# A change to a kernel

A Trainium2 kernel in Tile for eight cores. Each change is traced through the code before it is run; then its result is given, and at the end why.

## The inputs

From the reference program:

~~~python
D_MODEL = 1024
BATCH = 1
SEQ = 1024
DEPTH = 1
CONV_WIDTH = D_MODEL // 2
RWKV_WIDTH = D_MODEL - CONV_WIDTH
RWKV_HEAD = 64
RWKV_HEADS = RWKV_WIDTH // RWKV_HEAD
CONV_K = 31
DECAY_LORA = 64
A_LORA = 64
GATE_LORA = 160
D_FF = 2816
FFN_CONV_K = 3
N_RWKV_IN = 3 * RWKV_WIDTH + DECAY_LORA + A_LORA + GATE_LORA
N_IN = 2 * CONV_WIDTH + N_RWKV_IN
RWKV_SPLITS = (RWKV_WIDTH, 2 * RWKV_WIDTH, 3 * RWKV_WIDTH,
               3 * RWKV_WIDTH + DECAY_LORA, 3 * RWKV_WIDTH + DECAY_LORA + A_LORA)
RMS_EPS = 1e-6
LN_EPS = 1e-5
LNX_EPS = 64e-5
kernel_name = 'hymba_conformer_rwkv7_convffn_adaln'
~~~

The reference program's inputs, by name, type and shape, before any split over the cores:

~~~text
x: bfloat16 [1, 1024, 1024]
c: bfloat16 [1, 1024]
ada_w: bfloat16 [1, 1024, 6144]
ada_b: bfloat16 [1, 6144]
mix_pre_g: bfloat16 [1, 1024]
mix_post_g: bfloat16 [1, 1024]
w_in: bfloat16 [1, 1024, 2848]
conv_dw_w: bfloat16 [1, 31, 512]
conv_dw_b: bfloat16 [1, 512]
conv_ln_g: bfloat16 [1, 512]
conv_ln_b: bfloat16 [1, 512]
rwkv_mu: bfloat16 [1, 1824]
w0: bfloat16 [1, 512]
w2: bfloat16 [1, 64, 512]
a0: bfloat16 [1, 512]
a2: bfloat16 [1, 64, 512]
g2: bfloat16 [1, 160, 512]
k_k: bfloat16 [1, 512]
k_a: bfloat16 [1, 512]
r_k: bfloat16 [1, 8, 64]
lnx_g: bfloat16 [1, 512]
lnx_b: bfloat16 [1, 512]
w_out: bfloat16 [1, 1024, 1024]
ffn_pre_g: bfloat16 [1, 1024]
ffn_post_g: bfloat16 [1, 1024]
w_up: bfloat16 [1, 1024, 5632]
ffn_dw_w: bfloat16 [1, 3, 5632]
ffn_dw_b: bfloat16 [1, 5632]
w_down: bfloat16 [1, 2816, 1024]
~~~

## The kernel

This version passes the check below. Parts that the changes do not touch are left out, as marked.

~~~python
import numpy as np
import ml_dtypes
import concourse.tile as tile
import concourse.bass as bass
from concourse import mybir
from concourse.libnrt import PhysicalAddress
from concourse.replica_groups import get_dma_mask_from_physical, logical_to_physical_core_id
BF = mybir.dt.bfloat16
F32 = mybir.dt.float32
AF = mybir.ActivationFunctionType
OP = mybir.AluOpType
A8 = ("core_a", "core_b", "hbm")
GROUP = [list(range(8))]
NT = 22
HALF = 11
LOG2 = 0.6931471805599453
def input_shard_spec():
    return {"ada_w": (None, A8, None), "c": (None, A8)}
def _consts():
    p = np.arange(128)
    s = p % 64
    t = np.arange(64)
    ident = np.eye(128)
    bones = (p[:, None] // 64 == p[None, :] // 64).astype(np.float64)
    strict = s[:, None] < t[None, :]
    incl = s[:, None] <= t[None, :]
    blk = (s[:, None] // 8) == (t[None, :] // 8)
    g1 = np.concatenate([-1.0 * (strict & blk), -1.0 * incl], axis=1)
    g2 = np.concatenate([1.0 * strict, 1.0 * incl], axis=1)
    low = t[None, :] < s[:, None]
    md = -1.0 * (low & blk)
    mo = -1.0 * (low & ~blk)
    ist = (s[:, None] == t[None, :]) * 1.0
    ones = np.ones((128, 128))
    return np.concatenate([ident, bones, g1, g2, md, mo, ist, ones], axis=1).astype(ml_dtypes.bfloat16)
def kernel(tc, ins, outs):
    nc = tc.nc
    out = outs[0]
    V, S, G, T = nc.vector, nc.scalar, nc.gpsimd, nc.tensor
    NOSYNC = mybir.DependencyInfo(mybir.DependencyClass.NoSync, mybir.DependencyReason.DATA)
    after = {}
    class Ordered:
        def __init__(self, eng, key):
            self.eng, self.key = eng, key
        def __getattr__(self, name):
            f = getattr(self.eng, name)
            def call(*a, **kw):
                r = f(*a, **kw)
                if self.key in after:
                    tc.add_manual_dep(r.ins, after[self.key].ins.name, NOSYNC, reason="order")
                return r
            return call
    V, T, S = Ordered(V, "V"), Ordered(T, "T"), Ordered(S, "S")
    SYNC = mybir.DependencyInfo(mybir.DependencyClass.Sync, mybir.DependencyReason.DATA)
    const_np = _consts()
    const_d = nc.inline_tensor(const_np, name="kconst")
    flag_d = nc.inline_tensor(np.tile(np.array([[0, 1, 1, 1, 1, 1, 1, 1]], np.float32), (128, 1)), name="kflag")
    S.preload_act_table_set("natural_log_exp_and_others")
    big = tc.sbuf_pool(name="big", bufs=1)
# ... lines 60 to 62 left out
    PSB = {"A": 2, "Y": 2, "U": 1, "B": 3}
    def PS(shape=(128, 512), dt=F32, tag="A"):
        return ps_p.tile(list(shape), dt, tag=tag, bufs=PSB[tag], name="ps_" + tag)
    def mm(o, l, r, start=True, stop=True, **kw):
        return T.matmul(o, lhsT=l, rhs=r, start=start, stop=stop, **kw)
    def bc(ap, n):
        return ap.unsqueeze(2).broadcast_to([ap.shape[0], ap.shape[1], n])
    cst = big_p.tile([128, const_np.shape[1]], BF, name="cst")
    ident = cst[:, 0:128]
    bones = cst[:, 128:256]
    mG1 = cst[:, 256:384]
    mG2 = cst[:, 384:512]
    mD = cst[:, 512:576]
    mO = cst[:, 576:640]
    ist = cst[:, 640:704]
    ones = cst[:, 704:832]
    colA = big_p.tile([128, 128], F32, name="colA")
    colE = big_p.tile([128, 64], F32, name="colE")
    colC = big_p.tile([128, 136], F32, name="colC")
    colD = big_p.tile([128, 64], F32, name="colD")
    xT = big_p.tile([128, 8, 128], BF, name="xT")
    modR = big_p.tile([128, 32], F32, name="modR")
    wout = big_p.tile([128, 8, 1024], BF, tag="wout", name="wout")
    uyT = big_p.tile([128, 8, 128], BF, name="uyT")
    win = big_p.tile([128, 8, 2848], BF, tag="regA", name="win")
    ada_r = big_p.tile([128, 8, 2, 512], BF, tag="regB", name="ada_r")
    diag = big_p.tile([128, 4, 31, 128], BF, tag="regC", name="diag")
# ... lines 90 to 93 left out
    def t1k(shape=(128, 512), dt=BF):
        cnt[0] += 1
        return w.tile(list(shape), dt, tag="t1k", bufs=7, name=f"t1k_{cnt[0]}")
    def t2k(shape=(128, 512), dt=F32):
        cnt[0] += 1
        return w.tile(list(shape), dt, tag="t2k", bufs=6, name=f"t2k_{cnt[0]}")
# ... lines 100 to 102 left out
    ccol = w.tile([128, 1], BF, name="ccol")
    nc.sync.dma_start(out=ccol[:], in_=ins["c"][0, :].rearrange("(p o) -> p o", o=1))
    nc.sync.dma_start(out=ada[:, 0:2048], in_=ins["ada_w"][0, :, 0:2048])
    xo = t2k((128, 1024), BF)
# ... lines 107 to 110 left out
    flagt = w.tile([128, 8], F32, name="flagt")
    nc.scalar.dma_start(out=flagt[:], in_=flag_d[:, :])
    rA = w.tile([128, 128], BF, name="rA")
    rE = w.tile([64, 128], BF, name="rE")
    rB = w.tile([128, 128], BF, name="rB")
    rC = w.tile([128, 128], BF, name="rC")
    rD = w.tile([64, 128], BF, name="rD")
# ... lines 118 to 120 left out
    def rows(ap):
        return ap.rearrange("(r c) -> r c", c=128)
    small = []
    rowpos = {}
    def load_rows(t, tl, pos, name, n, src):
        rowpos[name] = (t, pos)
        small.append((tl[pos:pos + n, :], src))
        return pos + n
# ... lines 129 to 133 left out
    w2a2 = w.tile([128, 512], BF, name="w2a2")
    w0a0 = w.tile([1, 2, 512], BF, name="w0a0")
# ... lines 136 to 147 left out
    g2a = w.tile([128, 512], BF, name="g2a")
    g2b = w.tile([32, 512], BF, name="g2b")
# ... lines 150 to 155 left out
    small.append((rD[48:56, :], rows(ins["ffn_post_g"][0])))
    def cA(name, i=0):
        return cAr(name, 1, i)
    def cAr(name, n, i=0):
        t, q = rowpos[name]
        return (colA if t == "A" else colE)[:, q + i:q + i + n]
    def do_small(n):
        for _ in range(n):
            if small:
                o, i = small.pop(0)
                nc.sync.dma_start(out=o, in_=i)
    wv = ins["w_in"][0].rearrange("(k p) n -> p k n", p=128)
    bulk = []
    def crit():
        return tc.high_priority(offset=4000)
    def bulk_dma(o, i, depth=3):
        d = nc.sync.dma_start(out=o, in_=i)
        if len(bulk) >= depth:
            tc.add_manual_dep(d.ins, bulk[-depth].ins.name, SYNC, reason="pace")
        if bulk:
            tc.add_manual_dep(d.ins, bulk[-1].ins.name, NOSYNC, reason="order")
        bulk.append(d)
        return d
    RW = 1024
    EARLY = 2
    do_small(4)
    for lo, hi in ((RW + 1536, RW + 1824), (RW + 512, RW + 768), (RW + 768, RW + 1024),
                   (RW + 1024, RW + 1280), (RW + 1280, RW + 1536), (RW + 0, RW + 256), (RW + 256, RW + 512)):
        bulk_dma(win[:, :, lo:hi], wv[:, :, lo:hi])
        do_small(4)
    for lo in (0, 512, 256, 768):
# ... lines 187 to 196 left out
    def load_up(t0, n, tag, hold=None, a0=0, a1=99, tl=None):
        if tl is None:
            tl = big_p.tile([128, 8, 2, n * 128], BF, tag=tag, name=f"wup{t0}")
        for a in range(a0, min(a1, n), 2):
            b = min(a + 2, n)
            for gv in range(2):
                base = gv * 2816 + t0 * 128
                d = bulk_dma(tl[:, :, gv, a * 128:b * 128], wuv[:, :, base + a * 128:base + b * 128])
                if hold is not None and a == a0:
                    tc.add_manual_dep(d.ins, hold.ins.name, SYNC, reason="hold")
        for i in range(n):
            wup[t0 + i] = (tl, i)
        return tl
    ev1 = w.tile([128, 8, 16], F32, name="ev1")
    ev2 = w.tile([128, 8, 32], F32, name="ev2")
    mnR = w.tile([128, 8, 128], BF, name="mnR")
    stR = w.tile([128, 8, 64], BF, name="stR")
    cctx = tc.collective(replica_groups=GROUP, shared_outs=[ev1[:], ev2[:], mnR[:], stR[:]], sems=4)
    cc = cctx.__enter__()
    epsc = w.tile([128, 4], F32, name="epsc")
# ... lines 217 to 220 left out
    mhalf = w.tile([128, 1], F32, name="mhalf")
    V.memset(mhalf[:], -0.5)
    eps6 = big_p.tile([128, 1], F32, name="eps6")
    V.memset(eps6[:], 1e-6)
    def sigmoid_steps(dst, src, tmp, post_bias=None):
        S.activation(tmp, src, AF.Exp, scale=-1.0)
        S.activation(tmp, tmp, AF.Ln, bias=1.0)
        if post_bias is None:
            return S.activation(dst, tmp, AF.Exp, scale=-1.0)
        return S.activation(dst, tmp, AF.Exp, scale=-1.0, bias=post_bias)
    cf = w.tile([128, 4], F32, name="cf")
    V.tensor_scalar(cf[:, 0:1], ccol[:], -40.0, None, OP.max)
    sigmoid_steps(cf[:, 1:2], cf[:, 0:1], cf[:, 2:3])
    csb = w.tile([128, 1], BF, name="csb")
# ... lines 235 to 238 left out
    mine1 = w.tile([128, 16], F32, name="mine1")
    V.tensor_copy(mine1[:], pm[:])
    cc.remote_dma_broadcast_einops(ev1[:], mine1[:], remote_sem=cc.sems[0], repeat="R p f -> S p R f")
    cc.wait_inc(cc.sems[0], 16, acquire=[ev1[:]])
    def cols(dst, src, n, on_act=False):
        pt = PS((128, 128), BF)
        T.transpose(pt[:, 0:n], src[0:n, :], ident[0:n, 0:n])
        if on_act:
            S.activation(dst[:, 0:n], pt[:, 0:n], AF.Copy)
        else:
            V.tensor_copy(dst[:, 0:n], pt[:, 0:n])
    def keep_warm(src, n):
        pw_ = PS()
        for _ in range(n):
            mm(pw_[:], ones, src)
    keep_warm(cst[:, 0:512], 4)
    cols(colA, rA, 128)
    keep_warm(cst[:, 0:512], 1)
    ss = w.tile([128, 4], F32, name="ss")
    rst = w.tile([128, 4], F32, name="rst")
    flag = w.tile([128, 1], F32, name="flag")
    V.tensor_copy(flag[:], flagt[:, bass.ds(pid_v, 1)])
    sq_junk = t2k((128, 1024), BF)
    S.activation(sq_junk[:], xo[:], AF.Square, accum_out=ss[:, 0:1])
    sq_junk2 = t2k((128, 1024), BF)
    V.tensor_tensor_reduce(sq_junk2[0:32, :], xh[:], xh[:], 1.0, 0.0, OP.mult, OP.add, ss[0:32, 1:2])
    S.activation(rst[:, 0:1], ss[:, 0:1], AF.Ln, scale=1.0 / 1024, bias=epsc[:, 0:1])
    S.activation(rst[:, 2:3], rst[:, 0:1], AF.Exp, scale=-0.5)
    S.activation(rst[0:32, 1:2], ss[0:32, 1:2], AF.Ln, scale=1.0 / 1024, bias=epsc[0:32, 0:1])
    S.activation(rst[0:32, 3:4], rst[0:32, 1:2], AF.Exp, scale=-0.5)
    xn = t2k((128, 1024), BF)
    V.tensor_scalar(xn[:], xo[:], rst[:, 2:3], None, OP.mult)
    xnh = t2k((32, 1024), BF)
    V.tensor_scalar(xnh[:], xh[:], rst[0:32, 3:4], flag[0:32, :], OP.mult, OP.mult)
    ptn = [PS((128, 4, 128), BF, tag="Y") for _ in range(2)]
    for k in range(8):
        T.transpose(ptn[k % 2][:, k // 2, :], xn[:, k * 128:(k + 1) * 128], ident)
    pth = PS((128, 8, 32), BF)
    for k in range(8):
        T.transpose(pth[:, k, :], xnh[:, k * 128:(k + 1) * 128], ident[0:32, 0:32])
    colB = w.tile([128, 128], BF, name="colB")
    cols(colB, rB, 124, True)
    keep_warm(xn[:, 0:512], 3)
    modM = w.tile([128, 16], F32, name="modM")
    s1 = w.tile([128, 8], F32, name="s1")
    shf = w.tile([128, 8], F32, name="shf")
    hT = w.tile([128, 8, 160], BF, name="hT")
    hh = t1k((128, 8, 32))
    with crit():
        V.tensor_reduce(modM[:], ev1[:].rearrange("p r f -> p f r"), mybir.AxisListType.X, OP.add)
        V.tensor_tensor(modM[:], modM[:], cAr("ada_b", 16), OP.add)
        V.scalar_tensor_tensor(s1[:], modM[:, 8:16], 1.0, cAr("mix_pre_g", 8), OP.add, OP.mult)
        for k in range(8):
            if k % 2:
                S.activation(hT[:, k, 32:160], ptn[k % 2][:, k // 2, :], AF.Identity, scale=s1[:, k:k + 1], bias=modM[:, k:k + 1])
            else:
                V.tensor_scalar(hT[:, k, 32:160], ptn[k % 2][:, k // 2, :], s1[:, k:k + 1], modM[:, k:k + 1], OP.mult, OP.add)
        V.tensor_scalar(shf[:], modM[:, 0:8], flag[:], None, OP.mult)
        V.tensor_tensor(hh[:], pth[:], bc(s1[:], 32), OP.mult)
        V.tensor_tensor(hT[:, :, 0:32], hh[:], bc(shf[:], 32), OP.add)
    omu = w.tile([128, 15], F32, name="omu")
    V.tensor_scalar(omu[:], cAr("mu", 15), -1.0, 1.0, OP.mult, OP.add)
    def mkdiag(j):
        for a, b in ((0, 8), (8, 16), (16, 24), (24, 31)):
            G.tensor_tensor(diag[:, j, a:b, :], ident.unsqueeze(1).broadcast_to([128, b - a, 128]),
                            bc(colB[:, 0:124].rearrange("p (k j) -> p k j", j=4)[:, a:b, j], 128), OP.mult)
    for j in range(3):
        mkdiag(j)
    def proj(po, c0, m):
        for k in range(8):
            mm(po, win[:, k, c0:c0 + m], hT[:, k, :], start=(k == 0), stop=(k == 7))
    def shift(dst, po, mi, m=128):
        tmp = w.tile([128, 128], F32, tag="sht", bufs=3, name="sht")
        S.activation(tmp[0:m, :], po[0:m, 32:160], AF.Identity, scale=omu[0:m, mi:mi + 1])
        V.scalar_tensor_tensor(dst, po[0:m, 31:159], cA("mu", mi)[0:m, :], tmp[0:m, :], OP.mult, OP.add)
    rs = w.tile([128, 4, 128], BF, name="rs")
    ks = w.tile([128, 4, 128], BF, name="ks")
    vs = w.tile([128, 4, 128], BF, name="vs")
    def rkv_p(c0, h2, tag="A"):
        pp = PS((128, 2, 160), tag=tag)
        for i in range(2):
            proj(pp[:, i, :], c0 + (h2 * 2 + i) * 128, 128)
        return pp
    def rkv_s(pp, dst, m0, h2):
        for i in range(2):
            j = h2 * 2 + i
            shift(dst[:, j, :], pp[:, i, :], m0 + j)
    def rkv(dst, c0, m0, h2, tag="A"):
        rkv_s(rkv_p(c0, h2, tag), dst, m0, h2)
    uT = w.tile([128, 4, 160], BF, name="uT")
    pconv = PS((128, 4, 128), tag="Y")
    def u_proj_p(j, tag="A"):
        pu = PS((128, 2, 160), tag=tag)
        proj(pu[:, 0, :], j * 128, 128)
        proj(pu[:, 1, :], 512 + j * 128, 128)
        return pu
    def u_proj_s(j, pu):
        ug = w.tile([128, 160], F32, tag="ugt", bufs=3, name="ug")
        V.tensor_scalar(ug[:], pu[:, 1, :], -40.0, None, OP.max)
        us = w.tile([128, 160], F32, tag="ugt", bufs=3, name="us")
        sigmoid_steps(us[:], ug[:], ug[:])
        V.tensor_tensor(uT[:, j, :], pu[:, 0, :], us[:], OP.mult)
    uc = w.tile([128, 4, 128], BF, name="uc")
    def conv(j, q):
        for kk in range(8 * q, min(8 * q + 8, 31)):
            mm(pconv[:, j, :], diag[:, j, kk, :], uT[:, j, 2 + kk:2 + kk + 128], start=(kk == 0), stop=(kk == 30))
        if q == 3:
            S.activation(uc[:, j, :], pconv[:, j, :], AF.Identity, bias=cA("conv_dw_b", j))
    pl = PS((128, 3, 160))
    lor = t1k((128, 128), F32)
# ... lines 349 to 355 left out
    scm = w.tile([128, 512], BF, name="scm")
    V.memset(scm[:], 1.0)
    V.memset(scm[:].rearrange("p (a b) -> p a b", b=64)[:, :, 0:1], 0.0)
    Eex = w.tile([128, 8, 65], BF, name="Eex")
    V.memset(Eex[:, :, 0:1], 1.0)
    Einv = w.tile([128, 4, 128], BF, name="Einv")
    Pend = w.tile([128, 8], F32, name="Pend")
# ... lines 363 to 366 left out
    at = w.tile([128, 4, 128], BF, tag="at", bufs=1, name="at")
    kkn = t1k((128, 4, 128))
    bb = t1k((128, 4, 128))
    gd0 = w.tile([128, 128], F32, name="gd0")
    gd1 = w.tile([128, 128], F32, name="gd1")
    QR = [w.tile([128, 8, 64], BF, name=f"QR{q}") for q in range(2)]
    Bc = w.tile([128, 8, 64], BF, name="Bc")
    km = w.tile([128, 4, 128], BF, tag="km", bufs=1, name="km")
    k2 = w.tile([128, 4, 128], BF, name="k2")
    Kc = w.tile([128, 8, 64], BF, name="Kc")
    Bh = w.tile([128, 8, 64], BF, name="Bh")
    Kh = w.tile([128, 8, 64], BF, name="Kh")
    vc = w.tile([128, 4, 128], BF, tag="vc", bufs=1, name="vc")
    DiagP = w.tile([128, 8, 64], BF, name="DiagP")
    def v8(t):
        return t[:].rearrange("p a (c i) -> p (a c) i", c=2)
    with crit():
        proj(pl[:, 0, :], RW + 1536, 128)
        proj(pl[:, 1, :], RW + 1664, 128)
        proj(pl[0:32, 2, :], RW + 1792, 32)
        shift(lor[:], pl[:, 0, :], 12)
        V.tensor_scalar(tn[0:64, :], lor[0:64, :], 2.0, -40.0, OP.mult, OP.max)
        sigmoid_steps(tn2[0:64, :], tn[0:64, :], tn[0:64, :])
        V.tensor_scalar(lorb[0:64, :], tn2[0:64, :], 2.0, -1.0, OP.mult, OP.add)
        V.tensor_copy(lorb[64:128, :], lor[64:128, :])
        rkv(ks, RW + 512, 4, 0, "B")
        shift(gd0[:], pl[:, 1, :], 13)
        shift(gd1[0:32, :], pl[0:32, 2, :], 14, 32)
        rkv(ks, RW + 512, 4, 1, "B")
        cols(colE, rE, 64)
        pw = PS((128, 4, 128))
        for j in range(4):
            mm(pw[:, j, :], w0a0[0:1, 0, j * 128:(j + 1) * 128], ones[0:1, :], start=True, stop=False)
            mm(pw[:, j, :], w2a2[0:64, j * 128:(j + 1) * 128], lorb[0:64, :], start=False, stop=True)
        V.tensor_scalar(zw[:], pw[:], -40.0, None, OP.max)
        sigmoid_steps(zw[:], zw[:], zw[:], post_bias=mhalf[:])
        pa = PS((128, 4, 128))
        for j in range(4):
            mm(pa[:, j, :], w0a0[0:1, 1, j * 128:(j + 1) * 128], ones[0:1, :], start=True, stop=False)
            mm(pa[:, j, :], w2a2[64:128, j * 128:(j + 1) * 128], lorb[64:128, :], start=False, stop=True)
        V.tensor_scalar(za[:], pa[:], -40.0, None, OP.max)
        V.tensor_tensor_scan(cum[:], scm[:], zw[:].rearrange("p a b -> p (a b)"), 0.0, OP.mult, OP.add)
        for j in range(4):
            V.tensor_scalar(kx[:, j, :], ks[:, j, :], cA("k_k", j), None, OP.mult)
        V.tensor_tensor(sqk[:], kx[:], kx[:], OP.mult)
        S.activation(za[:], za[:], AF.Exp, scale=-1.0)
        S.activation(za[:], za[:], AF.Ln, bias=1.0)
        S.activation(at[:], za[:], AF.Exp, scale=-1.0)
        S.activation(Eex[:, :, 1:65], cum8, AF.Exp, scale=-1.0)
        S.activation(Einv[:].rearrange("p a b -> p (a b)"), cum[:], AF.Exp)
    with crit():
        psq = PS(tag="B")
        mm(psq[:], bones, sqk[:].rearrange("p a b -> p (a b)"))
        V.tensor_scalar(inv[:], psq[:], 1e-24, 2.0 ** 32, OP.max, OP.mult)
        S.activation(inv[:], inv[:], AF.Ln)
        inv_done = S.activation(invb[:].rearrange("p a b -> p (a b)"), inv[:], AF.Exp, scale=-0.5, bias=epsc[:, 3:4])
        V.tensor_tensor(kkn[:], kx[:], invb[:], OP.mult)
        V.tensor_tensor(bb[:], at[:], kkn[:], OP.mult)
        V.tensor_tensor(QR[0][:], v8(kkn), Eex[:, :, 0:64], OP.mult)
        Bc_done = V.tensor_tensor(Bc[:], v8(bb), v8(Einv), OP.mult)
    after["S"] = inv_done
    pvs = [rkv_p(RW + 1024, h2, "Y") for h2 in range(2)]
    pus = [u_proj_p(j) for j in range(2)]
    after["V"] = Bc_done
    oka = w.tile([128, 4], F32, name="oka")
    with crit():
        V.tensor_scalar(oka[:], cAr("k_a", 4), -1.0, 1.0, OP.mult, OP.add)
    S.activation(Pend[:].unsqueeze(2), cum8[:, :, 63:64], AF.Exp, scale=-1.0)
    with crit():
        G.tensor_tensor(Bh[:], Bc[:], bc(Pend[:], 64), OP.mult)
        G.tensor_tensor(DiagP[:], ist.unsqueeze(1).broadcast_to([128, 8, 64]), bc(Pend[:], 64), OP.mult)
    HC = [(h, c) for h in range(8) for c in range(2)]
    def ro(h):
        return slice(64 * (h % 2), 64 * (h % 2) + 64)
    def co(c):
        return slice(64 * c, 64 * c + 64)
    def mb(m, n=4):
        return m.unsqueeze(1).broadcast_to([128, n, m.shape[1]])
    def tile2(name, shape=(128, 4, 64), tag=None):
        return [w.tile(list(shape), BF, tag=f"{tag or name}_{e}", bufs=1, name=f"{name}_{e}") for e in range(2)]
    def half(tag="A", dt=F32):
        return PS((128, 4, 64), dt, tag=tag)
    Dm, Om, DT = tile2("Dm"), tile2("Om"), tile2("DT")
    RB, KQ, RK = tile2("RB"), tile2("KQ"), tile2("RK")
    P0T = tile2("P0T")
    pAs = []
    with crit():
        for e in range(2):
            pA = PS((128, 2, 4, 64), tag="B")
            for j in range(4):
                for c in range(2):
                    mm(pA[co(c), 0, j, :], Bc[ro(e), 2 * j + c, :], QR[0][ro(e), 2 * j + c, :])
                    pA_mm = mm(pA[co(c), 1, j, :], QR[0][ro(e), 2 * j + c, :], Bc[ro(e), 2 * j + c, :])
            V.tensor_tensor(DT[e][:], pA[:, 0, :, :], mb(mG1[:, 0:64]), OP.mult)
            V.tensor_tensor(Dm[e][:], pA[:, 1, :, :], mb(mD), OP.mult)
            V.tensor_tensor(P0T[e][:], DT[e][:], mb(ist), OP.add)
            pAs.append(pA)
        for e in range(2):
            V.tensor_tensor(Om[e][:], pAs[e][:, 1, :, :], mb(mO), OP.mult)
        for h2 in range(2):
            rkv_s(pvs[h2], vs, 8, h2)
    def f_m0():
        pm2 = PS((128, 32), tag="Y")
        for j in range(32):
            mm(pm2[:, j:j + 1], ada[:, 2048 + j * 128:2048 + (j + 1) * 128], csb[:])
        mine2 = w.tile([128, 32], F32, name="mine2")
        V.tensor_copy(mine2[:], pm2[:])
        cc.remote_dma_broadcast_einops(ev2[:], mine2[:], remote_sem=cc.sems[3], repeat="R p f -> S p R f")
        cc.wait_inc(cc.sems[3], 16, acquire=[ev2[:]])
    after["T"] = pA_mm
    f_m0()
    load_up(0, 4, "regB")
    for j in range(2):
        u_proj_s(j, pus[j])
    for j in range(2, 4):
        u_proj_s(j, u_proj_p(j))
    mkdiag(3)
    rkv(rs, RW, 0, 0)
    rkv(rs, RW, 0, 1)
    after.clear()
    regA = load_up(4, 11, "regA", a1=EARLY)
    RHS = w.tile([128, 8, 128], BF, tag="m2k", bufs=3, name="RHS")
    Vt = w.tile([128, 8, 64], BF, name="Vt")
    Bn = w.tile([128, 8, 64], BF, name="Bn")
    Kn = w.tile([128, 8, 64], BF, name="Kn")
    def tok_major(dst, src_of, scale=None, eng="s"):
        pt = PS((128, 4, 128), BF, tag="U")
        for j in range(4):
            T.transpose(pt[:, j, :], src_of(j), ident)
        i = pt[:].rearrange("p j (e k) -> p (j e) k", e=2)
        if scale is not None:
            S.activation(dst, i, AF.Copy, scale=scale)
        elif eng == "s":
            S.activation(dst, i, AF.Copy)
        else:
            V.tensor_copy(dst, i)
    def masked(dst, src, q, mk):
        for e in range(2):
            pg = half()
            for j in range(4):
                for c in range(2):
                    mm(pg[co(c), j, :], src[ro(e), 2 * j + c, :], QR[q][ro(e), 2 * j + c, :])
            S.activation(dst[e][:], pg[:], AF.Copy)
            G.tensor_tensor(dst[e][:], dst[e][:], mb(mk), OP.mult)
    def f_k2():
        for j in range(4):
            S.activation(km[:, j, :], at[:, j, :], AF.Identity, scale=cA("k_a", j), bias=oka[:, j:j + 1])
    def f_k3():
        V.tensor_tensor(k2[:], km[:], ks[:], OP.mult)
        V.tensor_tensor(Kc[:], v8(k2), v8(Einv), OP.mult)
        G.tensor_tensor(Kh[:], Kc[:], bc(Pend[:], 64), OP.mult)
    def f_v():
        pvm = PS(tag="U")
        mm(pvm[:], bones, vs[:].rearrange("p a b -> p (a b)"))
        V.scalar_tensor_tensor(vc[:].rearrange("p a b -> p (a b)"), pvm[:], -1.0 / 64,
                               vs[:].rearrange("p a b -> p (a b)"), OP.mult, OP.add)
        tok_major(Vt[:], lambda j: vc[:, j, :])
    def f_kq():
        for e in range(2):
            pg = half("U")
            for j in range(4):
                for c in range(2):
                    mm(pg[co(c), j, :], Kc[ro(e), 2 * j + c, :], QR[0][ro(e), 2 * j + c, :])
            V.tensor_tensor(KQ[e][:], pg[:], mb(mG2[:, 0:64]), OP.mult)
    def f_q():
        tok_major(RHS[:, :, 0:64], lambda j: QR[0][:, 2 * j:2 * j + 2, :].rearrange("p a b -> p (a b)"))
    def f_r():
        V.tensor_tensor(QR[1][:], v8(rs), Eex[:, :, 1:65], OP.mult)
        masked(RB, Bc, 1, mG1[:, 64:128])
    def f_rk():
        masked(RK, Kc, 1, mG2[:, 64:128])
    def f_bn():
        tok_major(Bn[:], lambda j: Bh[:, 2 * j:2 * j + 2, :].rearrange("p a b -> p (a b)"), scale=-1.0)
        tok_major(Kn[:], lambda j: Kh[:, 2 * j:2 * j + 2, :].rearrange("p a b -> p (a b)"))
    def f_kv():
        pkv = PS((128, 8, 64), tag="U")
        for h, c in HC:
            mm(pkv[co(c), h, :], KQ[h % 2][co(c), h // 2, :], Vt[co(c), h, :])
        S.activation(RHS[:, :, 64:128], pkv[:], AF.Copy)
    gs0 = t1k((128, 128))
    gs1 = t1k((128, 128))
    gg = w.tile([128, 4, 128], BF, name="gg")
    rk = w.tile([128, 4, 128], BF, tag="km", bufs=1, name="rk")
    brk = w.tile([128, 4, 128], BF, name="brk")
    A1 = w.tile([128, 4, 128], BF, tag="at", bufs=1, name="A1")
    A2 = w.tile([128, 4, 128], BF, tag="vc", bufs=1, name="A2")
    def f_g1():
        V.tensor_scalar(gd0[:], gd0[:], -40.0, None, OP.max)
        sigmoid_steps(gs0[:], gd0[:], gd0[:])
        V.tensor_scalar(gd1[0:32, :], gd1[0:32, :], -40.0, None, OP.max)
        sigmoid_steps(gs1[0:32, :], gd1[0:32, :], gd1[0:32, :])
    def f_g2():
        pgt = PS((128, 4, 128))
        for j in range(4):
            mm(pgt[:, j, :], g2a[:, j * 128:(j + 1) * 128], gs0[:], start=True, stop=False)
            mm(pgt[:, j, :], g2b[:, j * 128:(j + 1) * 128], gs1[0:32, :], start=False, stop=True)
        S.activation(gg[:], pgt[:], AF.Copy)
    def f_b1():
        V.tensor_tensor(rk[:], rs[:], k2[:], OP.mult)
        for j in range(4):
            V.tensor_scalar(brk[:, j, :], bones, cA("r_k", j), None, OP.mult)
    def f_b2():
        pb = PS((128, 4, 128))
        for j in range(4):
            mm(pb[:, j, :], brk[:, j, :], rk[:, j, :])
        V.tensor_tensor(A2[:], pb[:], vs[:], OP.mult)
    def f_b3():
        for j in range(4):
            V.scalar_tensor_tensor(A2[:, j, :], A2[:, j, :], cA("lnx_b", j), gg[:, j, :], OP.add, OP.mult)
    def f_b4():
        for j in range(4):
            S.activation(A1[:, j, :], gg[:, j, :], AF.Copy, scale=cA("lnx_g", j))
    mub = t1k((128, 128), F32)
    ud = w.tile([128, 4, 128], BF, name="ud")
# ... lines 581 to 583 left out
    ulc = t2k((128, 4, 128))
    def cv4(j):
        return [lambda q=q: conv(j, q) for q in range(4)]
    def f_c1():
        pmu = PS((128, 128))
        for j in range(4):
            mm(pmu[:], ones, uc[:, j, :], start=(j == 0), stop=(j == 3))
        S.activation(mub[:], pmu[:], AF.Copy, scale=1.0 / 512)
    def f_c2():
        V.tensor_tensor(ud[:], uc[:], mub[:].unsqueeze(1).broadcast_to([128, 4, 128]), OP.subtract)
    def f_c3():
        V.tensor_tensor(usq[:], ud[:], ud[:], OP.mult)
        pvr = PS((128, 128))
        for j in range(4):
            mm(pvr[:], ones, usq[:, j, :], start=(j == 0), stop=(j == 3))
        S.activation(ur[:], pvr[:], AF.Ln, scale=1.0 / 512, bias=epsc[:, 1:2])
        S.activation(ur[:], ur[:], AF.Exp, scale=-0.5)
    def f_c4():
        V.tensor_tensor(ul[:], ud[:], ur[:].unsqueeze(1).broadcast_to([128, 4, 128]), OP.mult)
    def f_c5():
        for j in range(4):
            S.activation(ul[:, j, :], ul[:, j, :], AF.Identity, scale=cA("conv_ln_g", j), bias=cA("conv_ln_b", j))
    def f_c6():
        V.tensor_scalar(ulc[:], ul[:], -40.0, None, OP.max)
        sigmoid_steps(ulc[:], ulc[:], ulc[:])
    def f_c7():
        V.tensor_tensor(uyT[:, 0:4, :], ul[:], ulc[:], OP.mult)
    gtg = big_p.tile([128, 8], F32, name="gtg")
    s2 = big_p.tile([128, 8], F32, name="s2")
    gfc = big_p.tile([128, 8], F32, name="gfc")
    shB = big_p.tile([128, 8, 128], BF, name="shB")
    gfr = big_p.tile([128, 1024], BF, name="gfr")
    dgs = t2k((128, 8, 128), BF)
    def f_m1():
        cols(colC, rC, 128)
        ptD = PS((128, 64), BF)
        T.transpose(ptD[:, 0:64], rD[0:64, :], ident[0:64, 0:64])
        V.tensor_copy(colD[:], ptD[:])
        V.tensor_copy(colC[:, 128:132], colD[:, 0:4])
    def f_m2():
        V.tensor_reduce(modR[:], ev2[:].rearrange("p r f -> p f r"), mybir.AxisListType.X, OP.add)
        V.tensor_tensor(modR[:], modR[:], cAr("ada_b", 32, 16), OP.add)
        V.tensor_tensor(gtg[:], modR[:, 0:8], cAr("mix_post_g", 8), OP.mult)
        V.scalar_tensor_tensor(s2[:], modR[:, 16:24], 1.0, cAr("ffn_pre_g", 8), OP.add, OP.mult)
        V.tensor_tensor(gfc[:], modR[:, 24:32], colD[:, 48:56], OP.mult)
        G.tensor_copy(shB[:], bc(modR[:, 8:16], 128))
        G.tensor_tensor(dgs[:], mb(ident, 8), bc(gfc[:], 128), OP.mult)
    def f_m3():
        for q in range(2):
            pgf = PS()
            for k in range(4):
                mm(pgf[:, k * 128:(k + 1) * 128], ones, dgs[:, 4 * q + k, :])
            S.activation(gfr[:, q * 512:(q + 1) * 512], pgf[:], AF.Copy)
    def f_x():
        ptx = PS((128, 8, 128), BF)
        for k in range(8):
            T.transpose(ptx[:, k, :], xo[:, k * 128:(k + 1) * 128], ident)
        S.activation(xT[:], ptx[:], AF.Copy)
    urgent = [f_k2, f_k3, f_q, f_v, f_kq, f_kv, f_bn]
    fillers = [f_g1] + cv4(0) + cv4(1) + []
    c2, c3 = cv4(2), cv4(3)
    def f_y(c):
        pR = half("B")
        for h in range(8):
            mm(pR[ro(h), h // 2, :], XQ(h)[co(c)], RB[h % 2][co(c), h // 2, :])
        V.tensor_tensor(RhT[c][:], pR[:], chk(QR[1][:], c), OP.add)
        for h in range(8):
            mm(pYc[c][ro(h), h // 2, :], Vt[co(c), h, :], RK[h % 2][co(c), h // 2, :], start=(h < 2), stop=False)
            mm(pYc[c][ro(h), h // 2, :], XV(h)[co(c)], RB[h % 2][co(c), h // 2, :], start=False, stop=False)
    post = {1: [c2[1]], 2: [c2[2], f_b1], 3: [c2[3], f_b2], 4: [c3[0], f_b4], 5: [c3[1], f_b3], 6: [c3[2], f_m1]}
    def fill(n=1):
        for _ in range(n):
            if fillers:
                fillers.pop(0)()
    def step(lhs, rhs, fins, nfill=1):
        with crit():
            step_(lhs, rhs, fins)
            if urgent:
                urgent.pop(0)()
        fill(nfill)
    def step_(lhs, rhs, fins):
        for e in range(2):
            po = half("B")
            STEP[0] += 1
            for j in range(4):
                for c in range(2):
                    mm(po[co(c), j, :], lhs[e][co(c), j, :], rhs[e][co(c), j, :])
            for f in fins:
                f(e, po)
    STEP = [0]
    def s_copy(dst):
        return lambda e, po: S.activation(dst[e][:], po[:], AF.Copy)
    def v_copy(dst):
        return lambda e, po: V.tensor_copy(dst[e][:], po[:])
    def v_add(dst, prev):
        return lambda e, po: V.tensor_tensor(dst[e][:], po[:], prev(e), OP.add)
# ... lines 680 to 696 left out
    X = tile2("X", (128, 4, 128))
    def prod2(lhs, rhs, dst):
        with crit():
            prod2_(lhs, rhs, dst)
    def prod2_(lhs, rhs, dst):
        for e in range(2):
            po = PS((128, 4, 128), tag="B")
            for j in range(4):
                for c in range(2):
                    mm(po[co(c), j, :], lhs[e][co(c), j, :], rhs(e, j)[co(c)])
            if e == 0:
                S.activation(dst[e][:], po[:], AF.Copy)
            else:
                V.tensor_copy(dst[e][:], po[:])
# ... lines 711 to 713 left out
    XQ = lambda h: X[h % 2][:, h // 2, 0:64]
    XV = lambda h: X[h % 2][:, h // 2, 64:128]
    def chk(t, c):
        return t.rearrange("p (j c) k -> p j c k", c=2)[:, :, c, :]
    def mmd(o, l, r, **kw):
        for q in range(2):
            last = mm(o[64 * q:64 * q + 64], l, r, **kw)
        return last
    Mm, Nm = late2("Mm", "Em"), late2("Nm", "ET")
    MTd = w.tile([128, 4, 64], BF, name="MTd")
    with crit():
        pMT = half("B")
        for h in range(8):
            mm(pMT[ro(h), h // 2, :], Bn[co(0), h, :], XQ(h)[co(0)])
        V.tensor_tensor(MTd[:], pMT[:], chk(DiagP[:], 0), OP.add)
        for c in (1, 0):
            pMN = PS((128, 2, 4, 64), tag="B")
            for h in range(8):
                mm(pMN[ro(h), 0, h // 2, :], XQ(h)[co(c)], Bn[co(c), h, :])
            for h in range(8):
                mm(pMN[ro(h), 1, h // 2, :], Kn[co(c), h, :], Vt[co(c), h, :], start=True, stop=False)
                mm(pMN[ro(h), 1, h // 2, :], Bn[co(c), h, :], XV(h)[co(c)], start=False, stop=True)
            V.tensor_tensor(Mm[c][:], pMN[:, 0, :, :], chk(DiagP[:], c), OP.add)
            S.activation(Nm[c][:], pMN[:, 1, :, :], AF.Copy)
    mnS = w.tile([128, 8, 128], BF, tag="m2k", bufs=3, name="mnS")
    def par(t, e):
        return t.rearrange("p (j e) k -> p j e k", e=2)[:, :, e, :]
    with crit():
        for e in range(2):
            pc = PS((128, 4, 128), tag="B")
            for j in range(4):
                mmd(pc[:, j, 0:64], MTd[ro(e), j, :], Mm[1][ro(e), j, :])
                mmd(pc[:, j, 64:128], Mm[1][ro(e), j, :], Nm[0][ro(e), j, :], start=True, stop=False)
                mmd(pc[:, j, 64:128], ist[ro(e), :], Nm[1][ro(e), j, :], start=False, stop=True)
            if e == 0:
                S.activation(par(mnS[:], e), pc[:], AF.Copy)
            else:
                mn_done = V.tensor_copy(par(mnS[:], e), pc[:])
    cc.remote_dma_broadcast_einops(mnR[:], mnS[:], remote_sem=cc.sems[1], rearrange="R p S f -> S p R f")
    cc.wait_inc(cc.sems[1], 16, acquire=[mnR[:]])
    fill(99)
    f_r()
    f_rk()
    f_g2()
    c2[0]()
    RhT = late2("RhT", "DT")
    stS = w.tile([128, 8, 64], BF, name="stS")
    G.memset(stS[:, 0, :], 0.0)
    with crit():
        mn_in = after["V"] = V.tensor_copy(stS[:, 1, :], mnR[:, 0, 64:128])
    for r in range(1, 7):
        with crit():
            pst = PS((128, 64), tag="B")
            after["T"] = mmd(pst[:], mnR[0:64, r, 0:64], stS[0:64, r, :])
            after["V"] = V.tensor_tensor(stS[:, r + 1, :], pst[:], mnR[:, r, 64:128], OP.add)
        for f in post[r]:
            f()
    load_up(4, 11, "regA", mn_in, EARLY, EARLY + 2, regA)
    cc.remote_dma_broadcast_einops(stR[:], stS[:], remote_sem=cc.sems[2], rearrange="R p S f -> S p R f")
    cc.wait_inc(cc.sems[2], 16, acquire=[stR[:]])
    cctx.__exit__(None, None, None)
    after.clear()
    pYc = [PS((128, 4, 64), tag="Y") for _ in range(2)]
    c3[3]()
    f_y(0)
    f_y(1)
    f_c1()
    f_c2()
    pO = [PS((128, 4, 128), tag="B") for _ in range(2)]
    def wout_u(i):
        for k in range(4):
            mm(pO[i // 4][:, i % 4, :], wout[:, k, i * 128:(i + 1) * 128], uyT[:, k, :], start=False, stop=(k == 3 and i % 4 == 3))
    with crit():
        pS1 = half()
        S1T = t1k((128, 4, 64))
        for h in range(8):
            after["T"] = mm(pS1[ro(h), h // 2, :], Mm[0][ro(h), h // 2, :], stR[ro(h), h, :])
        st_in = after["V"] = V.tensor_tensor(S1T[:], pS1[:], Nm[0][:], OP.add)
        for c in range(2):
            for h in range(8):
                st = stR[ro(h), h, :] if c == 0 else S1T[ro(h), h // 2, :]
                mm(pYc[c][ro(h), h // 2, :], st, RhT[c][ro(h), h // 2, :], start=False, stop=(h >= 6))
        pyv = []
        for c in range(2):
            ysq = t1k((128, 4, 64))
            ysq_a = S.activation(ysq[:], pYc[c][:], AF.Square)
            after.setdefault("S", ysq_a)
            pyv.append(half())
            mm(pyv[c][:].rearrange("p a b -> p (a b)"), bones, ysq[:].rearrange("p a b -> p (a b)"))
        for c in range(2):
            cs = slice(64 * c, 64 * c + 64)
            yo = t1k((128, 4, 64))
            V.tensor_tensor(yo[:], pYc[c][:], A1[:, :, cs], OP.mult)
            yr = t1k((128, 4, 64), F32)
            S.activation(yr[:], pyv[c][:], AF.Ln, scale=1.0 / 64, bias=epsc[:, 2:3])
            yr2 = t1k((128, 4, 64))
            S.activation(yr2[:], yr[:], AF.Exp, scale=-0.5)
            yd = t1k((128, 4, 64))
            V.tensor_tensor(yd[:], yo[:], yr2[:], OP.mult)
            V.tensor_tensor(uyT[:, 4:8, cs], yd[:], A2[:, :, cs], OP.add)
            for i in range(8):
                for k in range(4, 8):
                    yo_mm = mm(pO[i // 4][:, i % 4, cs], wout[:, k, i * 128:(i + 1) * 128], uyT[:, k, cs], start=(k == 4 and i % 4 == 0 and c == 0), stop=False)
    for f in (f_c3, f_c4, f_x, f_c5, f_m2, f_c6, f_c7):
        f()
    after["T"] = yo_mm
    for i in range(8):
        wout_u(i)
    f_m3()
    after.clear()
    load_up(4, 11, "regA", st_in, EARLY + 2, 99, regA)
    load_up(15, 7, "regC")
    p1.__exit__(None, None, None)
    p2 = tc.sbuf_pool(name="p2", bufs=1)
    w2p = p2.__enter__()
    wdn = w2p.tile([128, NT, 1024], BF, name="wdn")
    for q in range(0, NT, 2):
        bulk_dma(wdn[:, q:q + 2, :], wdv[:, q:q + 2, :])
    gat = big_p.tile([128, 8, 1024], BF, tag="wout", name="gat")
    zh = [w2p.tile([128, 9, 4 * n], BF, name=f"zh{n}") for n in (12, 10)]
# ... lines 834 to 837 left out
    def tsum(dst, parts, eps):
        ps = PS((128, 128))
        for k in range(8):
            mm(ps[:], ones, parts(k), start=(k == 0), stop=(k == 7))
        tmp = w2p.tile([128, 128], F32, tag="rs", bufs=2, name="rs")
        S.activation(tmp[:], ps[:], AF.Ln, scale=1.0 / 1024, bias=eps)
        return S.activation(dst[:], tmp[:], AF.Exp, scale=-0.5)
    def over4(t):
        return t[:].unsqueeze(1).broadcast_to([128, 4, 128])
    msq = [w2p.tile([128, 4, 128], BF, tag=f"tb{q}", name=f"msq{q}") for q in range(2)]
    S.activation(msq[0][:], pO[0][:], AF.Square)
    S.activation(msq[1][:], pO[1][:], AF.Square)
    mr = w2p.tile([128, 128], BF, name="mr")
    mg = [w2p.tile([128, 4, 128], BF, name=f"mg{q}") for q in range(2)]
    for q in (1, 0):
        V.tensor_tensor(mg[q][:], pO[q][:], bc(gtg[:, 4 * q:4 * q + 4], 128), OP.mult)
    tsum(mr, lambda k: msq[k // 4][:, k % 4, :], eps6[:])
    keep_warm(msq[1][:].rearrange("p a b -> p (a b)"), 6)
    x2T = w2p.tile([128, 8, 128], BF, name="x2T")
    xsq = w2p.tile([128, 8, 128], BF, tag="ta0", name="xsq")
# ... lines 858 to 865 left out
    xrb = w2p.tile([128, 128], BF, name="xrb")
    xg = w2p.tile([128, 8, 128], BF, tag="ta1", name="xg")
# ... lines 868 to 872 left out
    tc.add_manual_dep(pre.ins, rs_exp.ins.name, NOSYNC, reason="order")
    x2 = w2p.tile([128, 1024], BF, name="x2")
    def final_rows():
        ptx2 = PS((128, 8, 128), BF)
        for k in range(8):
            T.transpose(ptx2[:, k, :], x2T[:, k, :], ident)
        S.activation(x2[:], ptx2[:].rearrange("p a b -> p (a b)"), AF.Copy)
    final_rows()
    h2T = w2p.tile([128, 8, 128], BF, name="h2T")
# ... lines 882 to 887 left out
    act = w2p.tile([128, NT, 128], BF, name="act")
    cva = w2p.tile([128, 2, NT, 128], BF, name="cva")
    zl = [w2p.tile([128, 2, n, 2], BF, name=f"zl{n}") for n in (12, 10)]
    def fw_col(tap, tl):
        q = tap * 44 + tl
        return colC[:, q:q + 1]
    def fb_col(tl):
        return colD[:, 4 + tl:5 + tl]
    pD = [PS(tag="B") for _ in range(2)]
    def down(k, qs=(0, 1)):
        for q in qs:
            mm(pD[q][:], act[:, k, :], wdn[:, k, q * 512:(q + 1) * 512], start=(k == 0), stop=(k == NT - 1))
    def halo(hf, t0, n):
# ... lines 901 to 904 left out
        zp = w2p.tile([128, 2, n, 2], F32, name=f"zp{hf}")
        V.tensor_copy(zp[:].rearrange("p a b c -> p (a b c)"), zh[hf][:, bass.ds(pid_v, 1), :].rearrange("p a b -> p (a b)"))
        pr = w2p.tile([128, 2, n, 2], F32, name=f"pr{hf}")
        V.tensor_copy(pr[:], cva[:, :, t0:t0 + n, 0:2])
        cw = colC[:, 0:132].rearrange("p (t g m) -> p t g m", t=3, g=2)[:, :, :, t0:t0 + n]
        for zi, tap, tok in ((0, 0, 0), (1, 1, 0), (1, 0, 1)):
            tmpa = w2p.tile([128, 2, n], F32, name=f"tmpa{hf}{zi}{tok}")
            V.tensor_tensor(tmpa[:], zp[:, :, :, zi], cw[:, tap, :, :], OP.mult)
            added = V.tensor_tensor(pr[:, :, :, tok], pr[:, :, :, tok], tmpa[:], OP.add)
        sgh = w2p.tile([128, n, 2], F32, name=f"sgh{hf}")
# ... lines 915 to 918 left out
    for gi, (g0, g1) in enumerate(groups):
        n = g1 - g0
        hf, t0 = (0, 0) if gi < 3 else (1, 12)
        for gv in range(2):
# ... lines 923 to 939 left out
            else:
                zt = w2p.tile([128, 4, 128], BF, tag="zt", bufs=3, name="zt")
                S.activation(zt[:, 0:n, :], pz[:, 0:n, :], AF.Copy)
                V.tensor_copy(zlo, zt[:, 0:n, 126:128])
                c1 = w2p.tile([128, 4, 128], BF, tag="c1", bufs=2, name="c1")
                c0 = w2p.tile([128, 4, 128], BF, tag="c0", bufs=2, name="c0")
# ... lines 946 to 955 left out
        sg = w2p.tile([128, 4, 128], BF, tag="sg", bufs=2, name="sg")
# ... lines 957 to 971 left out
    tc.add_manual_dep(pre.ins, last_silu.ins.name, NOSYNC, reason="order")
# ... lines 973 to 975 left out
    fs = w2p.tile([128, 4], F32, name="fs")
    fj = w2p.tile([128, 512], BF, tag="tb0", name="fj")
    pg = [w2p.tile([128, 512], F32, tag=f"ta{q}", name=f"pg{q}") for q in range(2)]
# ... lines 979 to 985 left out
    fr = w2p.tile([128, 1], F32, name="fr")
    S.activation(fr[:], fs[:, 3:4], AF.Exp, scale=-0.5)
    QS = [slice(q * 256, (q + 1) * 256) for q in range(4)]
# ... lines 989 to 1018 left out
~~~

## The check

Each version is built for the chip and then run in the instruction-level simulator with its race detector on. The run must end, and the outputs must be finite and agree with the reference within bounds. A version can fail by a data race, a semaphore race, a deadlock, NaN or inf, wrong values, a read of memory that it has not written, or a refusal by the build. The simulator fills memory that was never written with NaN and refuses most reads of bytes that still belong to an earlier tile. Tile gives a tile its slot at its first write; tiles of one tag take their slots in the order in which the code first writes them, while other ready work may be reordered; a deadlock over slots is found when the kernel is built.

## Change 1, to the kernel above

~~~diff
--- before.py
+++ after.py
@@ -50,7 +50,7 @@
                     tc.add_manual_dep(r.ins, after[self.key].ins.name, NOSYNC, reason="order")
                 return r
             return call
-    V, T, S = Ordered(V, "V"), Ordered(T, "T"), Ordered(S, "S")
+    V, T, S, G = Ordered(V, "V"), Ordered(T, "T"), Ordered(S, "S"), Ordered(G, "G")
     SYNC = mybir.DependencyInfo(mybir.DependencyClass.Sync, mybir.DependencyReason.DATA)
     const_np = _consts()
     const_d = nc.inline_tensor(const_np, name="kconst")
@@ -177,7 +177,7 @@
         bulk.append(d)
         return d
     RW = 1024
-    EARLY = 2
+    EARLY = 4
     do_small(4)
     for lo, hi in ((RW + 1536, RW + 1824), (RW + 512, RW + 768), (RW + 768, RW + 1024),
                    (RW + 1024, RW + 1280), (RW + 1280, RW + 1536), (RW + 0, RW + 256), (RW + 256, RW + 512)):
@@ -251,6 +251,11 @@
         pw_ = PS()
         for _ in range(n):
             mm(pw_[:], ones, src)
+    def f_x():
+        ptx = PS((128, 8, 128), BF)
+        for k in range(8):
+            T.transpose(ptx[:, k, :], xo[:, k * 128:(k + 1) * 128], ident)
+        S.activation(xT[:], ptx[:], AF.Copy)
     keep_warm(cst[:, 0:512], 4)
     cols(colA, rA, 128)
     keep_warm(cst[:, 0:512], 1)
@@ -278,7 +283,9 @@
         T.transpose(pth[:, k, :], xnh[:, k * 128:(k + 1) * 128], ident[0:32, 0:32])
     colB = w.tile([128, 128], BF, name="colB")
     cols(colB, rB, 124, True)
-    keep_warm(xn[:, 0:512], 3)
+    keep_warm(xn[:, 0:512], 4)
+    f_x()
+    keep_warm(xn[:, 0:512], 5)
     modM = w.tile([128, 16], F32, name="modM")
     s1 = w.tile([128, 8], F32, name="s1")
     shf = w.tile([128, 8], F32, name="shf")
@@ -302,7 +309,7 @@
         for a, b in ((0, 8), (8, 16), (16, 24), (24, 31)):
             G.tensor_tensor(diag[:, j, a:b, :], ident.unsqueeze(1).broadcast_to([128, b - a, 128]),
                             bc(colB[:, 0:124].rearrange("p (k j) -> p k j", j=4)[:, a:b, j], 128), OP.mult)
-    for j in range(3):
+    for j in range(2):
         mkdiag(j)
     def proj(po, c0, m):
         for k in range(8):
@@ -370,6 +377,7 @@
     gd0 = w.tile([128, 128], F32, name="gd0")
     gd1 = w.tile([128, 128], F32, name="gd1")
     QR = [w.tile([128, 8, 64], BF, name=f"QR{q}") for q in range(2)]
+    oka = w.tile([128, 4], F32, name="oka")
     Bc = w.tile([128, 8, 64], BF, name="Bc")
     km = w.tile([128, 4, 128], BF, tag="km", bufs=1, name="km")
     k2 = w.tile([128, 4, 128], BF, name="k2")
@@ -394,6 +402,7 @@
         shift(gd1[0:32, :], pl[0:32, 2, :], 14, 32)
         rkv(ks, RW + 512, 4, 1, "B")
         cols(colE, rE, 64)
+        V.tensor_scalar(oka[:], cAr("k_a", 4), -1.0, 1.0, OP.mult, OP.add)
         pw = PS((128, 4, 128))
         for j in range(4):
             mm(pw[:, j, :], w0a0[0:1, 0, j * 128:(j + 1) * 128], ones[0:1, :], start=True, stop=False)
@@ -415,6 +424,7 @@
         S.activation(Eex[:, :, 1:65], cum8, AF.Exp, scale=-1.0)
         S.activation(Einv[:].rearrange("p a b -> p (a b)"), cum[:], AF.Exp)
     with crit():
+        G.tensor_tensor(km[:], at[:], bc(cAr("k_a", 4), 128), OP.mult)
         psq = PS(tag="B")
         mm(psq[:], bones, sqk[:].rearrange("p a b -> p (a b)"))
         V.tensor_scalar(inv[:], psq[:], 1e-24, 2.0 ** 32, OP.max, OP.mult)
@@ -427,11 +437,13 @@
     after["S"] = inv_done
     pvs = [rkv_p(RW + 1024, h2, "Y") for h2 in range(2)]
     pus = [u_proj_p(j) for j in range(2)]
+    prs = rkv_p(RW, 0, "U")
     after["V"] = Bc_done
-    oka = w.tile([128, 4], F32, name="oka")
     with crit():
-        V.tensor_scalar(oka[:], cAr("k_a", 4), -1.0, 1.0, OP.mult, OP.add)
+        km_op = G.tensor_tensor(km[:], km[:], bc(oka[:], 128), OP.add)
     S.activation(Pend[:].unsqueeze(2), cum8[:, :, 63:64], AF.Exp, scale=-1.0)
+    after["G"] = km_op
+    mkdiag(2)
     with crit():
         G.tensor_tensor(Bh[:], Bc[:], bc(Pend[:], 64), OP.mult)
         G.tensor_tensor(DiagP[:], ist.unsqueeze(1).broadcast_to([128, 8, 64]), bc(Pend[:], 64), OP.mult)
@@ -465,6 +477,7 @@
             V.tensor_tensor(Om[e][:], pAs[e][:, 1, :, :], mb(mO), OP.mult)
         for h2 in range(2):
             rkv_s(pvs[h2], vs, 8, h2)
+        rkv_s(prs, rs, 0, 0)
     def f_m0():
         pm2 = PS((128, 32), tag="Y")
         for j in range(32):
@@ -481,7 +494,6 @@
     for j in range(2, 4):
         u_proj_s(j, u_proj_p(j))
     mkdiag(3)
-    rkv(rs, RW, 0, 0)
     rkv(rs, RW, 0, 1)
     after.clear()
     regA = load_up(4, 11, "regA", a1=EARLY)
@@ -509,8 +521,7 @@
             S.activation(dst[e][:], pg[:], AF.Copy)
             G.tensor_tensor(dst[e][:], dst[e][:], mb(mk), OP.mult)
     def f_k2():
-        for j in range(4):
-            S.activation(km[:, j, :], at[:, j, :], AF.Identity, scale=cA("k_a", j), bias=oka[:, j:j + 1])
+        pass
     def f_k3():
         V.tensor_tensor(k2[:], km[:], ks[:], OP.mult)
         V.tensor_tensor(Kc[:], v8(k2), v8(Einv), OP.mult)
@@ -634,13 +645,8 @@
             for k in range(4):
                 mm(pgf[:, k * 128:(k + 1) * 128], ones, dgs[:, 4 * q + k, :])
             S.activation(gfr[:, q * 512:(q + 1) * 512], pgf[:], AF.Copy)
-    def f_x():
-        ptx = PS((128, 8, 128), BF)
-        for k in range(8):
-            T.transpose(ptx[:, k, :], xo[:, k * 128:(k + 1) * 128], ident)
-        S.activation(xT[:], ptx[:], AF.Copy)
     urgent = [f_k2, f_k3, f_q, f_v, f_kq, f_kv, f_bn]
-    fillers = [f_g1] + cv4(0) + cv4(1) + []
+    fillers = [f_m1, f_g1] + cv4(0) + cv4(1) + []
     c2, c3 = cv4(2), cv4(3)
     def f_y(c):
         pR = half("B")
@@ -650,7 +656,7 @@
         for h in range(8):
             mm(pYc[c][ro(h), h // 2, :], Vt[co(c), h, :], RK[h % 2][co(c), h // 2, :], start=(h < 2), stop=False)
             mm(pYc[c][ro(h), h // 2, :], XV(h)[co(c)], RB[h % 2][co(c), h // 2, :], start=False, stop=False)
-    post = {1: [c2[1]], 2: [c2[2], f_b1], 3: [c2[3], f_b2], 4: [c3[0], f_b4], 5: [c3[1], f_b3], 6: [c3[2], f_m1]}
+    post = {1: [f_r, f_b1], 2: [f_rk, f_b2], 3: [c3[0], f_g2], 4: [c3[1], f_b4], 5: [c3[2], f_b3], 6: [c3[3]]}
     def fill(n=1):
         for _ in range(n):
             if fillers:
@@ -752,10 +758,8 @@
     cc.remote_dma_broadcast_einops(mnR[:], mnS[:], remote_sem=cc.sems[1], rearrange="R p S f -> S p R f")
     cc.wait_inc(cc.sems[1], 16, acquire=[mnR[:]])
     fill(99)
-    f_r()
-    f_rk()
-    f_g2()
-    c2[0]()
+    for f in c2:
+        f()
     RhT = late2("RhT", "DT")
     stS = w.tile([128, 8, 64], BF, name="stS")
     G.memset(stS[:, 0, :], 0.0)
@@ -774,7 +778,6 @@
     cctx.__exit__(None, None, None)
     after.clear()
     pYc = [PS((128, 4, 64), tag="Y") for _ in range(2)]
-    c3[3]()
     f_y(0)
     f_y(1)
     f_c1()
@@ -794,6 +797,9 @@
                 st = stR[ro(h), h, :] if c == 0 else S1T[ro(h), h // 2, :]
                 mm(pYc[c][ro(h), h // 2, :], st, RhT[c][ro(h), h // 2, :], start=False, stop=(h >= 6))
         pyv = []
+        pkw = PS(tag="U")
+        for _ in range(12):
+            mm(pkw[:], ones, cst[:, 0:512])
         for c in range(2):
             ysq = t1k((128, 4, 64))
             ysq_a = S.activation(ysq[:], pYc[c][:], AF.Square)
@@ -814,7 +820,7 @@
             for i in range(8):
                 for k in range(4, 8):
                     yo_mm = mm(pO[i // 4][:, i % 4, cs], wout[:, k, i * 128:(i + 1) * 128], uyT[:, k, cs], start=(k == 4 and i % 4 == 0 and c == 0), stop=False)
-    for f in (f_c3, f_c4, f_x, f_c5, f_m2, f_c6, f_c7):
+    for f in (f_c3, f_c4, f_c5, f_m2, f_c6, f_c7):
         f()
     after["T"] = yo_mm
     for i in range(8):
~~~

### Trace

1. The diff in its order.
   - G becomes an `Ordered` wrapper with key "G".
   - `EARLY` 2→4 moves the cuts of the regA loads.
   - `f_x` moves up: one A bank, reads xo, writes xT. It runs between `keep_warm` calls of 4 and 5.
   - `mkdiag` runs for j=0,1 first. `mkdiag(2)` comes after `km_op`.
   - `oka` is allocated earlier and written after `cols(colE, rE, 64)`.
   - km is formed by two G operations instead of four activations in `f_k2`, which becomes `pass`.
   - `prs` takes the U bank for the first half of rs. Its shift goes into the pA crit block.
   - `after["G"] = km_op`.
   - `f_m1` becomes the first filler; `f_r`, `f_rk`, `f_g2` and `c3[3]` move into `post`, and all of c2 runs before the loop.
   - `pkw` takes U for 12 matmuls.

2. Wrapper on G. `__getattr__` returns `call`, which runs the method and adds an edge only while the key is in `after`. The key is set to `km_op` after that operation was made, so edges run only from later G operations to an earlier one: mkdiag(2), Bh, DiagP, mkdiag(3). Can a cycle form? `km_op` needs km, oka and at, and none of these reads diag, Bh or DiagP. The next `after.clear()` removes the key before `masked` and `G.memset`. No cycle. Left-out uses of G go through the same method call.

3. The km values. First `km = at * k_a`, then `km = km + oka`, with oka = 1 − k_a. The old form was at·k_a + oka. The algebra is equal, with one extra bf16 rounding of a product of modest size. Shapes: at is [128,4,128]; `bc` makes [128,4,1] into [128,4,128]. All operands are SBUF, so the Trainium skill's rule that GpSimd cannot touch PSUM is respected. Is k_a present? It is read through `cAr`, from colA or colE; both are written before `oka`, colE by `cols(colE, rE, 64)` directly above. `at` is written by the Exp in the preceding crit block. The second G operation reads the same elements as the first wrote, and Tile tracks the read after write. `f_k3` then reads a written km.

4. Slots sharing km's and at's tags. rk uses tag km with one slot, first written in `f_b1` (now post[1]) after `f_k3` reads km. A1 uses tag at, first written in `f_b4` (post[4]); the readers of at are bb and the first km product, both earlier. Closed by the emission order of `urgent` before `post`.

5. Bank U, one slot. Order of first writes: prs, then the U tiles of the urgent list (f_q, f_v, f_kq, f_kv, f_bn), then pkw. prs is [128,2,160] F32, 1280 bytes, inside a 2048-byte bank. Group i=0 ends before i=1 starts, so the second start does not break a live sum. Does its release wait on anything behind U? `rkv_s(prs, rs, 0, 0)` needs omu, S after inv_done and V after Bc_done. Neither of those reads a U tile: psq is B and ks came from B. The matmuls need win columns 1024..1279 and hT, both independent of U. Each sht temporary is used at once, with three slots. The chain ends.

6. Bank A, two slots. pth holds one until `hh` after ev1. The other slot serves in turn: colB's transpose, keep_warm, ptx of `f_x` (8×128 BF = 2048 bytes, one bank), keep_warm. ptx is released by the ACT copy into xT, which waits only on xo and ident. No operation needed for ev1 sits behind pth, since pm and mine1 come earlier. Later pus hold both A slots until `u_proj_s`; between those points only B, Y and U are asked for, so prs on U does not close a ring.

7. Bank Y, two slots: ptn0, ptn1, pvs0, pvs1, pm2, pconv, pYc0, pYc1. pYc1 needs pconv back. Its last reader is the activation in conv(3,3), now in post[6], earlier than before. Conv trips: fillers run j=0 and j=1, c2 runs q=0..3 before the loop, c3 q=0,1,2,3 at r=3,4,5,6. Does a start for j=3 land inside the j=2 sum? It would clear the bank's bits, as the Trainium skill says of first_mm. c3[0] carries an edge to the r=3 matmul, which needs mnR; c2 is emitted before that and carries none, with uT and diag made earlier. The groups stay sequential in emission, and the stretch of code between them is longer than before.

8. diag for j=2. mkdiag(2) writes diag[:,2] after km_op; its first reader is conv(2,0) in the c2 loop. diag[:,3] is written before c3. regC is taken over by `load_up(15, 7, "regC")` after all convs. Settled by order.

9. The regrouped `post`, trip by trip. r=1: `f_r` writes QR[1] and RB, `f_b1` rk. r=2: `f_rk` reads Kc and QR[1]; `f_b2` reads brk, rk, vs and writes A2 into vc's slot, vc's reads being done in `f_v`. r=3: `f_g2` writes gg from gs0 and gs1, filled by `f_g1`, drained at latest by `fill(99)`. r=4: `f_b4` reads gg. r=5: `f_b3` reads A2 and gg. r=6: c3[3]. `f_y(0)` follows, reading RB, RK and QR[1], all written. RhT takes DT's tag; late2's body is left out, but its call is unchanged.

10. `f_m1` earlier. It reads rC and rD, filled by queued small loads before the projections (some lines left out); the remaining printed code adds none later. colC and colD have bufs=1 space in big with no shared tag. `f_m2` still reads colD afterwards. The t1k tiles gs0 and gs1 live until r=3 instead of before the loop. Among the printed t1k tiles, mub and S1T are first written after the loop, so they do not stand in front of that release.

11. EARLY. First call: a=0,2, two halves each, four loads covering tiles 0..3. Second: a0=4, a1=6, so a=4. Third: 6, 8, 10, the last 10:11. The union is 0..10, each once. `hold` applies at a==a0. Does the first regA write precede win's last read? The tile takes win's slot, so it waits for the release after the `rkv(rs, RW, 0, 1)` matmuls. Pacing edges point only back along `bulk`.

12. xT and pkw. xT is its own big tile, written from xo once; xo's earlier last read only frees a t2k slot sooner. pkw writes 512 F32 columns, one bank, on TensorE alone, with start=True each time, and nothing reads it. It sits in U, apart from pYc (Y), pyv (A) and pO (B), so it clears no bits of an open sum.

13. Weighing. No certain fault appears on any printed line. The riskiest new access is prs holding the single U bank with a reader in a raised-priority block; it closes because `rkv_s(prs, rs, 0, 0)` waits on nothing that needs U. The remaining doubt is a slot deadlock through left-out t1k or late2 lines. The forecast is a pass.

Verdict before the run: it passes the check (chance of passing: 85 in 100).

### Result

The version failed with a data race.

~~~text
concourse.bass_interp.WorkerRaceCondition: Worker process crashed during simulation: 5 (exit code 1), 8 (exit code 1)
Worker 5 raised bass_rust.PsumBankConflict: PSUM bank conflict (core 4): PE WRITE(ps_Y_1580) and the earlier PE WRITE(ps_Y_1580) both use PSUM bank 2, partitions 64-95, and nothing orders them: the earlier instruction is PE instruction #1810 and engine PE is only synchronized with PE instructions through #1778. PSUM collision: two Tensor Engine matmuls from different row tiles (stationary operands at SBUF partitions 0 and 64, tiling mode 64x64) write the same PSUM bank quadrant (partitions 64-127 and 64-127) without ordering. The PE array runs different row tiles of one tiling mode concurrentl [cut]
Prior Instruction I-1607 :  PE Matmult out=[dt.float32@ps_Y_1580_set+16576:[[256, 64], [1, 64]]] in=[dt.bfloat16@RB_1_600_set+192:[[256, 64], [1, 64]], dt.bfloat16@X_1_1224_set+448:[[512, 64], [1, 64]]] start_tensor_calc=False stop_tensor_calc=False tile_size=(64, 64) tile_position=(0, 64) ldweights=False  layer=timed_kernel
Current Instruction I-1655 :  PE Matmult out=[dt.float32@ps_Y_1580_set+16384:[[256, 64], [1, 64]]] in=[dt.bfloat16@RhT_0_1441_set+16384:[[256, 64], [1, 64]], dt.bfloat16@stR_186_set+32832:[[512, 64], [1, 64]]] start_tensor_calc=False stop_tensor_calc=False tile_size=(64, 64) tile_position=(64, 64) ldweights=False  layer=timed_kernel
Prior Instruction Traceback:
File "kernel.py", line 781, in kernel
f_y(0)
File "kernel.py", line 658, in f_y
mm(pYc[c][ro(h), h // 2, :], XV(h)[co(c)], RB[h % 2][co(c), h // 2, :], start=False, stop=False)
File "kernel.py", line 67, in mm
return T.matmul(o, lhsT=l, rhs=r, start=start, stop=stop, **kw)
File "kernel.py", line 48, i
~~~

## Why change 1 failed

Another version passed the same check. Against the failing version:

~~~diff
--- before.py
+++ after.py
@@ -652,10 +652,11 @@
         pR = half("B")
         for h in range(8):
             mm(pR[ro(h), h // 2, :], XQ(h)[co(c)], RB[h % 2][co(c), h // 2, :])
-        V.tensor_tensor(RhT[c][:], pR[:], chk(QR[1][:], c), OP.add)
         for h in range(8):
             mm(pYc[c][ro(h), h // 2, :], Vt[co(c), h, :], RK[h % 2][co(c), h // 2, :], start=(h < 2), stop=False)
-            mm(pYc[c][ro(h), h // 2, :], XV(h)[co(c)], RB[h % 2][co(c), h // 2, :], start=False, stop=False)
+            loc = mm(pYc[c][ro(h), h // 2, :], XV(h)[co(c)], RB[h % 2][co(c), h // 2, :], start=False, stop=False)
+        rh = V.tensor_tensor(RhT[c][:], pR[:], chk(QR[1][:], c), OP.add)
+        tc.add_manual_dep(rh.ins, loc.ins.name, SYNC, reason="row tiles")
     post = {1: [f_r, f_b1], 2: [f_rk, f_b2], 3: [c3[0], f_g2], 4: [c3[1], f_b4], 5: [c3[2], f_b3], 6: [c3[3]]}
     def fill(n=1):
         for _ in range(n):
~~~

The pair is named. `f_y(0)` ends with the h=7 matmul of `XV(h)[co(c)]`, which contracts over partitions 0 to 63 and writes `ro(7)`, partitions 64 to 127: `tile_position=(0, 64)`. The state matmul for c=0, h=1 reads `stR[ro(h), h, :]` at partition 64 and writes the same quadrants of the same `pYc[0]` bank: `tile_position=(64, 64)`. The columns differ (192 and 0), but the bank does not.

The state matmul waits for `RhT[0]` and `stR`. Of the matmuls in `f_y(0)`, the `RhT` add waits only for those of `pR`, which precede the local `pYc` matmuls, so that wait covers the tensor engine only through #1778, not #1810. A wait for `S1T` would cover them if the `pS1` matmuls run after them, in the order the code writes them, but only c=1 reads `S1T`.

The deciding rule is in the message and in the Trainium skill's PSUM page: different row tiles of one tiling mode may not write one bank × quadrant together, and software must order them.

In the repair, `rh` waits for `loc`, so each state matmul follows its local ones. This is a cure, for both banks.

A chip can be harmed: that page reports error 1004, measured at 4 or more columns, and here there are 64. Whether these two would really overlap is not run.

The same lines passed before; no printed edge protected them, so probably an incidental wait of the old schedule did; which one is not shown.

The trace in hindsight. Step 7 followed bank Y only for slot release and for starts that clear a live sum, and step 9 said of the local matmuls only "`f_y(0)` follows, reading RB, RK and QR[1], all written". No step asked which array rows the writers of `pYc` use. Step 12 compared `pkw` with other banks but left the writers inside `pYc` unexamined.

Setting `co(c)` beside `ro(h)` would have shown it. For c=0 the local matmuls use rows 0 to 63 for every h, while the state matmuls use rows 64 to 127 for odd h, on the same output partitions. The mirror case holds for c=1 and even h.

The next question was what the c=0 state matmul waits for. `RhT[0]` depends on `pR` and `QR[1]`, and reads of `stR` wait for a count that the senders raise; neither covers this core's local `pYc` matmuls. Queue order was thus the only thing left, and the change moved `c3[3]` and `f_m1` away from this stretch.

Step 13 therefore had no ground for "No certain fault". Its deadlock doubt did not come about.

To carry over. When tensor-engine work is moved around a PSUM accumulation, list the row tile of every matmul into that bank × quadrant; where two of one tiling mode differ, find a wait or an explicit drain that covers the earlier matmul itself, not just one emitted before it.
